# A change to a kernel

A Trainium2 kernel in Tile. Each change is traced through the code before it is run; then its result is given, and at the end why.

## The inputs

From the reference program:

~~~python
D_MODEL = 1024
BATCH = 1
SEQ = 512
DEPTH = 2
N_CONV_LAYERS = DEPTH // 2
N_ATTN_LAYERS = DEPTH - N_CONV_LAYERS
N_HEADS = 8
HEAD_DIM = D_MODEL // (2 * N_HEADS)
V_HEAD_DIM = 2 * HEAD_DIM
CONV_WIDTH = 31
FFN_CONV_WIDTH = 3
D_FF = ((8 * D_MODEL // 3 + 255) // 256) * 256
N_BUCKETS = 32
MAX_DISTANCE = 128
MAX_EXACT = N_BUCKETS // 2
Q_BLOCK = 128
EPS = 1e-6
DEPTH_2 = 1
A_HEADS = 8
A_HEAD_DIM = 64
A_WIDTH = A_HEADS * A_HEAD_DIM
IDX_HEADS = 4
IDX_DIM = 64
TOPK_MAX = 256
B_HEADS = 8
B_NOPE_DIM = 64
B_ROPE_DIM = 32
B_QK_DIM = B_NOPE_DIM + B_ROPE_DIM
B_V_DIM = 64
B_WIDTH = B_HEADS * B_V_DIM
Q_LORA = 256
KV_LORA = 128
ROPE_THETA = 10000.0
REL_BUCKETS = 32
REL_MAX_DIST = 128
N_BRANCHES = 2
D_FF_2 = 4 * D_MODEL
NEG_INF = -1e30
IN_SIZES = (A_WIDTH, A_HEAD_DIM, A_HEAD_DIM, IDX_HEADS * IDX_DIM, IDX_DIM, IDX_HEADS,
            Q_LORA, KV_LORA, B_ROPE_DIM, N_BRANCHES * D_MODEL)
D_IN = sum(IN_SIZES)
_drawn_inputs = setup_inputs
def setup_inputs(seed=0):
    out = dict(first_inputs(seed))
    for name, value in second_inputs(seed + 1).items():
        if name != "x":
            out[name + "_2"] = value
    return out
def setup_inputs(seed=0):
    import zlib
    import numpy as np
    out = dict(_drawn_inputs(seed))
    spreads = {}
    factors = {'cm_b1': 4.041,
     'cm_ln_b': 3.046,
     'lam': 3.021,
     'ffn_dwb': 3.052,
     'attn_norm_g_2': 7.311,
     'b_gate_2': 8.0,
     'q_latent_norm_g_2': 8.0,
     'kv_latent_norm_g_2': 8.0,
     'mlp_norm_g_2': 4.028,
     'final_norm_g_2': 2.769}
    for name, (base, spread) in spreads.items():
        noise = np.random.default_rng([zlib.crc32(name.encode()), seed]).standard_normal(out[name].shape)
        drawn = base * np.exp(spread * noise) if base else spread * noise
        out[name] = __import__('jax').numpy.asarray(drawn.astype(out[name].dtype))
    for name, factor in factors.items():
        out[name] = (out[name] * factor).astype(out[name].dtype)
    return out
~~~

## The kernel

This version passes the check below. Parts that the changes do not touch are left out, as marked.

~~~python
from contextlib import ExitStack
import itertools
import math
import concourse.bass as bass
import concourse.tile as tile
from concourse import mybir
from concourse._compat import with_exitstack
F32 = mybir.dt.float32
F32R = mybir.dt.float32r
BF16 = mybir.dt.bfloat16
I32 = mybir.dt.int32
AF = mybir.ActivationFunctionType
ALU = mybir.AluOpType
AX = mybir.AxisListType
PSUM = bass.MemoryType.PSUM
DRAM = bass.MemoryType.DRAM
S = 512
D = 1024
NT = 4
DFF = 2816
NF = DFF // 128
CW = 31
EPS = 1e-6
NEG = -1e30
SENT = -3.0e38
THR = [0, 1, 2, 3, 4, 5, 6, 7, 8, 9, 10, 11, 12, 13, 14, 15,
       16, 19, 21, 24, 27, 31, 35, 40, 46, 52, 59, 67, 77, 87, 99, 113]
LINIT = 0.8 - 0.6 * math.exp(-0.3 * 1)
PE_TAPS = [7, 3, 3, 7, 11, 19, 19, 22]
POOL_TAPS = [2, 3, 3, 1, 5, 0, 2, 2]
START_PAIRS = 3
START_POOL = False
START_GROUPS = [(0, 1), (1, 1), (2, 2), (4, 2), (6, 2)]
DELAY = 18
CONV_MOD = (2, 3, 5, 7)
FFN_MOD = ()
FFN_RATE = 2
INS = ['x', 'mod_w', 'mod_b', 'norm_g', 'cm_b2', 'lam', 'rel_bias', 'positions_2', 'rel_bias_2', 'final_norm_g_2']
class Pair:
    def __init__(self, his, los):
        self.his, self.los = his, los
    def hi(self, k, a=0, b=S):
        return self.his[k // 2][:, k % 2, a:b]
    def lo(self, k, a=0, b=S):
        return self.los[k // 2][:, k % 2, a:b]
class Builder:
    def __init__(self, ctx, tc, t):
        self.tc, self.nc, self.t = tc, tc.nc, t
        E = ctx.enter_context
        self.gp = E(tc.tile_pool(name="g", bufs=48))
        self.cp = E(tc.tile_pool(name="c", bufs=1))
        self.smp = E(tc.tile_pool(name="sm", bufs=24))
        self.pp = E(tc.tile_pool(name="ps", bufs=8, space=PSUM))
        self.dp = E(tc.tile_pool(name="dr", bufs=1, space=DRAM))
        self.uid = 0
        self.pieces = {}
        self.specs, self.aux, _ = piece_list()
        self.n_dma = self.n_split = self.n_got = 0
        self.la, self.ld = 3, 5
        self.bg = []
        self.late = []
        self.delay = DELAY
        self.bgrate = 0
        self.hi_dve = 0
        self.lo_pool = False
        self.branch = False
    def nm(self, p):
        self.uid += 1
        return f"{p}{self.uid}"
    def G(self, shape, dt=F32, n="g"):
        return self.gp.tile(shape, dt, tag="g", name=self.nm(n))
    def C(self, shape, dt=F32, n="c"):
        return self.cp.tile(shape, dt, tag=self.nm("ct"), name=self.nm(n))
    def SM(self, w, dt=F32, n="sm"):
        return self.smp.tile([128, w], dt, tag="sm", name=self.nm(n))
    def PS(self, shape=None, n="ps", dt=F32):
        return self.pp.tile(shape or [128, 512], dt, tag="ps", name=self.nm(n))
    def wap(self, off, shape):
        k, n = shape[1], shape[2]
        return self.t['w_all'][off:off + 128 * k * n].rearrange("(p k n) -> p k n", p=128, k=k)
    def _dma(self):
        i = self.n_dma
        key, shape, off = self.specs[i]
        raw = self.G(shape, n="wr")
        self.nc.sync.dma_start(out=raw, in_=self.wap(off, shape))
        self.pieces[i] = raw
        self.n_dma += 1
# ... lines 88 to 101 left out
    def ahead(self, n=None):
        while self.n_split < min(self.n_got + (self.la if n is None else n), len(self.specs)):
            self._split()
        while self.n_dma < min(self.n_got + self.ld, len(self.specs)):
            self._dma()
    def get(self, key):
        i = self.n_got
        assert self.specs[i][0] == key, (self.specs[i][0], key)
        self.n_got += 1
        self.ahead()
        self.tick()
        return self.pieces.pop(i)
    def tick(self, n=None):
        for _ in range(self.bgrate if n is None else n):
            if self.late and self.late[0][1] <= 0:
                try:
                    next(self.late[0][2])
                except StopIteration:
                    self.late.pop(0)
            for e in self.late:
                e[1] -= 1
            while self.bg:
                try:
                    next(self.bg[0][1])
                    break
                except StopIteration:
                    self.bg.pop(0)
    def finish(self, tag):
        while any(b[0] == tag for b in self.bg):
            t, g = self.bg.pop(0)
            for _ in g:
                pass
        while any(e[0] == tag for e in self.late):
            for _ in self.late.pop(0)[2]:
                pass
    def col(self, name):
        a, n = COLS[name]
        return self.colt[:, a:a + n]
    def rstd(self, ss, n, w=1):
        sd = self.SM(w)
        self.nc.scalar.activation(out=sd, in_=ss, func=AF.Sqrt, scale=1.0 / n, bias=self.eps)
        r = self.SM(w)
        self.nc.vector.reciprocal(out=r, in_=sd)
        return r
    def mm3(self, ps, lh, ll, rh, rl, start, stop):
        mm = self.nc.tensor.matmul
        mm(ps, lh, rh, start=start, stop=False)
        mm(ps, lh, rl, start=False, stop=False)
        mm(ps, ll, rh, start=False, stop=stop)
    def up_mm(self, ps, w, h, a=0, b=S, nk=8, m=128):
        wh, wl = w
        for k in range(nk):
            self.mm3(ps[:m, a:b], wh[:, k, :m], wl[:, k, :m], h.hi(k, a, b), h.lo(k, a, b), k == 0, k == nk - 1)
    def newpair(self, nk, n="h"):
        return Pair([self.G([128, 2, S], F32R, n=n + "h") for _ in range((nk + 1) // 2)],
                    [self.G([128, 2, S], F32R, n=n + "l") for _ in range((nk + 1) // 2)])
    def mac_pool(self, acc, src, s, first=False):
        nc, n = self.nc, src.shape[-1]
        p = acc if first else self.G([128, n], n="mp")
        nc.gpsimd.tensor_tensor(out=p, in0=src, in1=s.to_broadcast([128, n]), op=ALU.mult)
        if not first:
            nc.gpsimd.tensor_tensor(out=acc, in0=acc, in1=p, op=ALU.add)
# ... lines 164 to 167 left out
        def load(k):
            r = self.G([128, 1024], n="mraw")
            nc.sync.dma_start(out=r, in_=t['mod_w'][l, k * 128:(k + 1) * 128, j * 1024:(j + 1) * 1024])
            raws.append(r)
# ... lines 172 to 193 left out
    def mod_end(self, l, j, kind, g, acc, gb):
        nc = self.nc
        if kind == 'col':
# ... lines 197 to 199 left out
            yield
            self.mod[l, j] = self.mod_fin(ps, l, j, g, 0, 8)
        else:
            for hf in range(2):
# ... lines 204 to 206 left out
                nc.vector.tensor_mul(gb[:, hf * 512:hf * 512 + 512], ps, gb[:, hf * 512:hf * 512 + 512])
            self.mod[l, j] = gb
        yield
    def mod_fin(self, ps, l, j, g, k0, n, o=None):
        nc = self.nc
        if o is None:
            o = self.C([128, 8], n="mcol")
        oo = o[:, k0:k0 + n]
        nc.vector.tensor_add(oo, ps, self.col(('mb', l, j))[:, k0:k0 + n])
        if g is not None:
            nc.vector.scalar_tensor_tensor(out=oo, in0=oo, scalar=1.0, in1=g[:, k0:k0 + n], op0=ALU.add, op1=ALU.mult)
        return o
    def sumsq(self, src, ss, n=1024):
        self.nc.scalar.activation(out=self.junk[:, :n], in_=src, func=AF.Square, accum_out=ss)
    def xr_of(self, tok, spill=True):
        nc = self.nc
        ss = self.SM(1)
        self.sumsq(self.x[tok], ss)
        r = self.rstd(ss, D)
        xr = self.G([128, 1024], n="xr")
        nc.vector.tensor_scalar(out=xr, in0=self.x[tok], scalar1=r, scalar2=None, op0=ALU.mult)
        if spill:
            nc.scalar.dma_start(out=self.xd[tok * 128:tok * 128 + 128, :], in_=self.x[tok])
        self.x[tok] = None
        self.xsrc[tok] = self.xd if spill else self.t['x'][0]
        return xr
    def reload(self):
        for tok in range(NT):
            if self.x[tok] is None:
                self.x[tok] = self.G([128, D], n="x")
                self.nc.scalar.dma_start(out=self.x[tok], in_=self.xsrc[tok][tok * 128:tok * 128 + 128, :])
    def transp(self, src, nb=8):
        out = []
        for q in range((nb + 3) // 4):
            ps = self.PS([128, 4, 128])
            for i in range(min(4, nb - 4 * q)):
                k = 4 * q + i
                self.nc.tensor.transpose(ps[:, i, :], src[:, k * 128:(k + 1) * 128], self.ident)
            out.append(ps)
        return out
    def evac_mod(self, ps, tok, h, A, sh):
        nc = self.nc
        hf = self.G([128, 8, 128], n="hf")
        for k in range(8):
            nc.scalar.activation(out=hf[:, k, :], in_=ps[k // 4][:, k % 4, :], func=AF.Identity,
                                 scale=A[:, k:k + 1], bias=sh[:, k:k + 1])
        self.put(hf, tok, h)
    def put(self, hf, tok, h):
        nc = self.nc
        s = slice(tok * 128, tok * 128 + 128)
        for q in range(4):
            nc.vector.tensor_copy(h.his[q][:, :, s], hf[:, 2 * q:2 * q + 2, :])
            nc.vector.tensor_sub(h.los[q][:, :, s], hf[:, 2 * q:2 * q + 2, :], h.his[q][:, :, s])
    def evac_gain(self, ps, tok, h, g):
        hf = self.G([128, 8, 128], n="hf")
        for k in range(8):
            gk = g[:, k:k + 1] if g.shape[1] > 1 else g[:, 0:1]
            self.nc.scalar.activation(out=hf[:, k, :], in_=ps[k // 4][:, k % 4, :], func=AF.Copy, scale=gk)
        self.put(hf, tok, h)
    def post_norm(self, tok, y0, ps1, gb):
        nc = self.nc
        ss = self.SM(2)
        junk = self.junk[:, 0:512]
        nc.scalar.activation(out=junk, in_=y0, func=AF.Square, accum_out=ss[:, 0:1])
        nc.scalar.activation(out=junk, in_=ps1, func=AF.Square, accum_out=ss[:, 1:2])
        s1 = self.SM(1)
        nc.vector.tensor_add(s1, ss[:, 0:1], ss[:, 1:2])
        r = self.rstd(s1, D)
# ... lines 275 to 277 left out
        nc.vector.tensor_add(self.x[tok], self.x[tok], tmp)
    def down(self, act, nk, key, half0, chain, T, E, tail=4, bias=None, early=False, tokens=None):
        nc = self.nc
        pk = list(range(0, nk, 2))
        def mm(ps, tok, w, k0, n):
            a, b = tok * 128, tok * 128 + 128
            for i in range(n):
                k = k0 + i
                self.mm3(ps, act.hi(k, a, b), act.lo(k, a, b), w[0][:, i, :], w[1][:, i, :],
                         k == 0 and bias is None, k == nk - 1)
        def begin(ps, half):
            if bias is not None:
                for i, bt in enumerate(bias):
                    nc.tensor.matmul(ps, self.ones1r, bt[:, half * 512:half * 512 + 512], start=i == 0, stop=False)
        if early:
            self.reload()
        ps = [self.PS(n="acc") for _ in range(NT)]
        if tokens:
            la, self.la = self.la, 0
            rate, self.bgrate = self.bgrate, 0
            ws = [self.get((key, 0, k0)) for k0 in pk]
            self.bgrate = rate
            for tok in range(NT):
                tokens(tok)
                self.la = min(la, tok)
# ... lines 303 to 307 left out
                if tok > 1:
                    self.tick(2 * rate)
        else:
            for k0 in pk:
                w = self.get((key, 0, k0))
                for tok in range(NT):
                    if k0 == 0:
                        begin(ps[tok], 0)
# ... lines 316 to 318 left out
        self.reload()
        ps = [self.PS(n="acc") for _ in range(NT)]
        head, tl = pk[:-tail], pk[-tail:]
        if head:
            for k0 in head:
                w = self.get((key, 1, k0))
                for tok in range(NT):
                    if k0 == 0:
                        begin(ps[tok], 1)
                    mm(ps[tok], tok, w, k0, min(2, nk - k0))
        ws = [(self.get((key, 1, k0)), k0, min(2, nk - k0)) for k0 in tl]
        def part(tok, a, b):
            if not head and a == 0:
                begin(ps[tok], 1)
            for w, k0, n in ws[a:b]:
                mm(ps[tok], tok, w, k0, n)
# ... lines 335 to 348 left out
        chain(3, ps[3])
    def down8(self, act, key, chain, T, E, bias=None, pre=None):
        nc = self.nc
        la, self.la = self.la, 0
        rate, self.bgrate = self.bgrate, 0
        ws = [self.get((key, 0, k0)) for k0 in range(0, 8, 2)]
        self.bgrate = rate
        for tok in range(NT):
            if pre:
                while not pre(tok):
                    yield
            a, b = tok * 128, tok * 128 + 128
            ps = []
            for half in range(2):
                p = self.PS(n="acc")
                ps.append(p)
                if half and not tok:
                    ws += [self.get((key, 1, k0)) for k0 in range(0, 8, 2)]
                if bias is not None:
                    for i, bt in enumerate(bias):
                        nc.tensor.matmul(p, self.ones1r, bt[:, half * 512:half * 512 + 512], start=i == 0, stop=False)
                for k in range(8):
                    w = ws[half * 4 + k // 2]
                    self.mm3(p, act.hi(k, a, b), act.lo(k, a, b), w[0][:, k % 2, :], w[1][:, k % 2, :],
                             k == 0 and bias is None, k == 7)
                    if k == 5 and half == 1 and tok:
                        T(tok - 1)
                        E(tok - 1)
                    if k < 7:
                        yield
                self.tick(rate)
            if tok == NT - 1:
                self.la = la
                self.ahead()
            chain(tok, *ps)
            yield
    def start_units(self, units, h, T, E, nA=4, first=2):
        ps = []
        for i in range(nA):
            key, m, post = units[i]
            w = self.get(key)
            p = self.PS(n="up")
            ps.append((w, p, m, post))
            self.up_mm(p, w, h, 0, 256, m=m)
            if i == 0 and first == 2:
                T(2)
                E(2)
            if i == (2 if first == 2 else 1):
                T(3)
                E(3)
        for w, p, m, post in ps:
            self.up_mm(p, w, h, 256, 512, m=m)
            post(p)
        self.units(units[nA:], h)
    def units(self, units, h):
        for key, m, post in units:
            w = self.get(key)
            p = self.PS(n="up")
            self.up_mm(p, w, h, m=m)
            post(p)
GATE_ORDER = [8, 9, 10, 11, 12, 13, 14, 15, 0, 1, 2, 3, 4, 5, 6, 7]
def piece_list():
    P, lay, aux = [], [], {}
    off = [0]
    def add(key, shape, fn):
        P.append((key, shape, off[0]))
        lay.append(fn)
        off[0] += shape[0] * shape[1] * shape[2]
    def up(key, w, cols, nk=8):
        def fn(i):
            v = w(i).reshape(nk, 128, -1).transpose(1, 0, 2)
            return [v[:, :, c0:c0 + n] for c0, n in cols]
        add(key, [128, nk, sum(n for _, n in cols)], fn)
    def down(key, w, nk):
        for half in range(2):
            for k0 in range(0, nk, 2):
                n = min(2, nk - k0)
                add((key, half, k0), [128, n, 512], lambda i, k0=k0, n=n, half=half: [
                    w(i)[k0 * 128:(k0 + n) * 128, half * 512:half * 512 + 512].reshape(n, 128, 512).transpose(1, 0, 2)])
    W = START_PAIRS * 128
# ... lines 429 to 431 left out
    for j in range(START_PAIRS, 8):
        up(('w1', 'a', j), lambda i: i['cm_w1'][0], [(j * 128, 128)])
        up(('w1', 'g', j), lambda i: i['cm_w1'][0], [(1024 + j * 128, 128)])
    down('w2', lambda i: i['cm_w2'][0], 8)
    def ffn(l):
        for j in range(NF):
            up(('fi', l, 'g', j), lambda i: i['ffn_w_in'][l], [(j * 128, 128)])
            up(('fi', l, 'v', j), lambda i: i['ffn_w_in'][l], [(DFF + j * 128, 128)])
        down(('fo', l), lambda i: i['ffn_w_out'][l], NF)
# ... lines 441 to 447 left out
    def wi(i):
        return i['w_in_2'][0]
# ... lines 450 to 456 left out
    def uq(i, a, e):
        return [i['w_uq_2'][0].reshape(2, 128, 8, 96)[:, :, :, a:e].transpose(1, 0, 2, 3).reshape(128, 2, 8 * (e - a))]
# ... lines 459 to 486 left out
COL_VECS = [('c', 8, lambda i: i['c'][0]), ('n00', 8, lambda i: i['norm_g'][0, 0]),
# ... lines 488 to 501 left out
COLS, NCOL = {}, 0
# ... lines 503 to 506 left out
def layout(inputs):
    import numpy as np
    P, aux, lay = piece_list()
    parts = []
    for fn in lay:
        v = fn(inputs)
        parts.append(np.ascontiguousarray(v[0] if len(v) == 1 else np.concatenate(v, axis=-1)).reshape(-1))
    d = {n: np.ascontiguousarray(inputs[n]) for n in INS}
    d['w_all'] = np.concatenate(parts)
    d['cols'] = np.ascontiguousarray(np.concatenate([f(inputs).reshape(n, 128).T for _, n, f in COL_VECS], axis=1))
    d.update(_consts())
    return d
class Stop(Exception):
    pass
@with_exitstack
def tile_model(ctx, tc, t, out, stop=None):
    b = Builder(ctx, tc, t)
    with tc.manual_schedule():
        try:
            program(b, t, out, stop)
        except Stop:
            pass
def program(b, t, out, stop):
    nc = b.nc
    ng = t['norm_g']
    def dump():
        b.reload()
        for tok in range(NT):
            nc.sync.dma_start(out=out[0, tok * 128:tok * 128 + 128, :], in_=b.x[tok])
        raise Stop
# ... lines 537 to 547 left out
    b.xd = b.dp.tile([S, D], F32, name="xd")
    b.mod = {}
    b.cact = b.C([128, 8], n="cact")
    nc.scalar.activation(out=b.cact, in_=b.col('c'), func=AF.Silu)
# ... lines 552 to 557 left out
    def m_load(k0, nk):
        for c in (1, 0):
            for r in range(nk):
                off, shape = b.aux['m0', c, k0, r]
                raws[c, k0, r] = b.G(shape, n="mraw")
                nc.sync.dma_start(out=raws[c, k0, r], in_=b.wap(off, shape))
    def m_acc(k0, nk):
        ac = accs[k0] = b.G([128, 2, nk * 128], n="macc")
        for k in range(8):
            for c in (1, 0):
                w = raws[c, k0, k // (8 // nk)][:, k % (8 // nk), :]
                if not c and START_POOL:
                    b.mac_pool(ac[:, 0, :], w, b.cact[:, k:k + 1], not k)
                elif not k:
                    nc.vector.tensor_scalar(out=ac[:, c, :], in0=w, scalar1=b.cact[:, 0:1], scalar2=None, op0=ALU.mult)
                else:
# ... lines 574 to 576 left out
    def m_fin(k0, nk):
        ps = b.PS([128, 2, nk])
        for c in (1, 0):
            for i in range(nk):
                nc.tensor.matmul(ps[:, c, i:i + 1], accs[k0][:, c, i * 128:i * 128 + 128], b.ones[:, 0:1],
                                 start=True, stop=True)
        b.mod_fin(ps[:, 1, :], 0, 1, b.col('n00'), k0, nk, A0)
        b.mod_fin(ps[:, 0, :], 0, 0, None, k0, nk, sh0)
    def h_t(k):
        ps = b.PS([128, 4, 128])
        for tok in range(NT):
            nc.tensor.transpose(ps[:, tok, :], xrs[tok][:, k * 128:k * 128 + 128], b.ident)
        return ps
    def h_evac(k, ps):
        p = ps.rearrange("p a c -> p (a c)")
        hf = b.G([128, 512], n="hf")
        nc.scalar.activation(out=h.hi(k), in_=p, func=AF.Identity, scale=A0[:, k:k + 1], bias=sh0[:, k:k + 1])
        nc.scalar.activation(out=hf, in_=p, func=AF.Identity, scale=A0[:, k:k + 1], bias=sh0[:, k:k + 1])
        nc.vector.tensor_sub(h.lo(k), hf, h.hi(k))
    cb1, cdwb, lng, lnb = b.col('b1'), b.col('dwb'), b.col('lng'), b.col('lnb')
# ... lines 597 to 599 left out
    def diags(js):
        for j in js:
            dg[j] = []
            for k in range(PE_TAPS[j]):
                if k % 8 == 0:
                    dg[j].append((b.G([128, 8, 128], F32R, n="dh"), b.G([128, 8, 128], F32R, n="dl")))
                for tt, d in zip((taph, tapl), dg[j][k // 8]):
                    nc.scalar.activation(out=d[:, k % 8, :], in_=b.ident, func=AF.Copy,
                                         scale=tt[:, k * 8 + j:k * 8 + j + 1].bitcast(F32))
                if k % 2:
                    yield
            yield
    b.la, b.ld, b.lo_pool = 0, 0, True
    m_load(*START_GROUPS[0])
    b.x = [b.G([128, D], n="x") for i in range(NT)]
    b.xsrc = {}
    for tok in range(NT):
        nc.sync.dma_start(out=b.x[tok], in_=t['x'][0, tok * 128:tok * 128 + 128, :])
    for _ in m_acc(*START_GROUPS[0]):
        pass
    xrs = [b.xr_of(tok, spill=False) for tok in range(NT)]
    b._dma()
    m_load(*START_GROUPS[1])
# ... lines 623 to 631 left out
    def steps(n):
        for _ in range(n):
            next(gemv, None)
# ... lines 635 to 647 left out
        def mms(i0, i1):
            for i in range(i0, i1):
                b.mm3(acc[i], wh[:, 0, i * 128:i * 128 + 128], wl[:, 0, i * 128:i * 128 + 128], h.hi(k), h.lo(k),
                      k == 0, k == 7)
# ... lines 652 to 666 left out
    b.la, b.ld, b.lo_pool = 3, 5, False
    b2 = []
    brow = b.G([1, 1024], n="b2")
    nc.sync.dma_start(out=brow, in_=t['cm_b2'][0:1])
    for i in range(2):
        b2.append(b.G([1, 1024], F32R, n="b2s"))
    nc.vector.tensor_copy(b2[0], brow)
    nc.vector.tensor_sub(b2[1], brow, b2[0])
    z = [b.G([128, 2, S], n="z") for _ in range(4)]
    u, zp, pz = {}, {}, {}
    def glu(j, pa, pg):
        sg = b.G([128, 512], n="sg")
        nc.scalar.activation(out=sg, in_=pg, func=AF.Sigmoid, bias=cb1[:, 8 + j:9 + j])
        uf, uh, ul = b.G([128, CW - 1 + S], n="u"), b.G([128, CW - 1 + S], F32R, n="uh"), b.G([128, CW - 1 + S], F32R, n="ul")
        nc.vector.memset(uf[:, 0:CW - 1], 0.0)
        nc.vector.scalar_tensor_tensor(out=uf[:, CW - 1:], in0=pa, scalar=cb1[:, j:j + 1], in1=sg,
                                       op0=ALU.add, op1=ALU.mult)
        nc.scalar.copy(uh, uf)
        nc.vector.tensor_sub(ul, uf, uh)
        u[j] = (uf, uh, ul)
    def conv_pe(j):
        n = PE_TAPS[j]
        uf, uh, ul = u[j]
        zp[j] = b.PS(n="zp")
        for k in range(n):
            dh, dl = dg[j][k // 8]
            b.mm3(zp[j], dh[:, k % 8, :], dl[:, k % 8, :], uh[:, k:k + S], ul[:, k:k + S], k == 0, k == n - 1)
        dg.pop(j)
        k = CW - 1
        pz[j] = b.G([128, 512], n="pz")
        nc.scalar.activation(out=pz[j], in_=uf[:, k:k + S], func=AF.Identity, scale=taps[:, k * 8 + j:k * 8 + j + 1],
                             bias=cdwb[:, j:j + 1])
        k = CW - 2 - POOL_TAPS[j]
        nc.scalar.activation(out=z[j // 2][:, j % 2, :], in_=uf[:, k:k + S], func=AF.Copy, scale=taps[:, k * 8 + j:k * 8 + j + 1])
        for k in range(CW - 1 - POOL_TAPS[j], CW - 1):
            b.mac_pool(pz[j], uf[:, k:k + S], taps[:, k * 8 + j:k * 8 + j + 1])
    def conv_dve(j):
        uf = u[j][0]
        zz = z[j // 2][:, j % 2, :]
        pend = [zz, zp[j]]
        ks = list(range(PE_TAPS[j], CW - 2 - POOL_TAPS[j]))
        for i, k in enumerate(ks):
            a = pend[i % 2]
            nc.vector.scalar_tensor_tensor(out=a, in0=uf[:, k:k + S], scalar=taps[:, k * 8 + j:k * 8 + j + 1], in1=a,
                                           op0=ALU.mult, op1=ALU.add)
        nc.vector.tensor_add(zz, zz, zp.pop(j))
        nc.vector.tensor_add(zz, zz, pz.pop(j))
        u.pop(j)
    dgen = diags([4, 5, 6, 7])
    rb = rel_biases(b, t)
    b.bg = [(k, b.mod_chunk(*a, act=CONV_MOD)) for k, a in [
        ('m02', (0, 2, 'bc', ng[0, 1])), ('m04', (0, 4, 'col', b.col('n02'))), ('m03', (0, 3, 'col'))]]
    glu(0, acc[0], acc[START_PAIRS])
    for j in range(8):
        b.tick(3)
        next(rb, None)
        if START_PAIRS + j < 8:
            q = START_PAIRS + j
            pa, pg = b.PS(n="up"), b.PS(n="up")
            b.up_mm(pa, b.get(('w1', 'a', q)), h)
            if j == 0:
                for i in range(1, START_PAIRS):
                    glu(i, acc[i], acc[START_PAIRS + i])
                del acc
                for _ in ex:
                    pass
                conv_pe(0)
            b.up_mm(pg, b.get(('w1', 'g', q)), h)
        next(rb, None)
        for _ in range(6):
            next(dgen, None)
        b.tick(3)
        if j < 7:
            conv_pe(j + 1)
        conv_dve(j)
        b.tick(3)
        if START_PAIRS + j < 8:
            glu(q, pa, pg)
    b.lo_pool = True
    b.ahead(4)
    b.lo_pool = False
    b.branch = True
    for _ in rb:
        pass
    a_ = b.newpair(8)
    mv = b.C([128, NT, 2], n="mv")
    lsd, lrs, lnbias = b.SM(4), b.SM(4), b.SM(4)
    pst = {}
    for tok in range(NT):
        s = slice(tok * 128, tok * 128 + 128)
        pst[tok] = []
        st = b.SM(12)
        for q in range(2):
            p = b.PS([128, 4, 128])
            for i in range(4):
                k = 4 * q + i
                nc.tensor.transpose(p[:, i, :], z[k // 2][:, k % 2, s], b.ident)
            pst[tok].append(p)
            nc.vector.bn_stats(out=st[:, q * 6:q * 6 + 6], in_=p.rearrange("p a c -> p (a c)"))
        nc.vector.bn_aggr(out=mv[:, tok, :], in_=st.rearrange("p (a c) -> p a c", c=6))
        nc.scalar.activation(out=lsd[:, tok:tok + 1], in_=mv[:, tok, 1:2], func=AF.Sqrt, bias=b.eps)
    nc.vector.reciprocal(out=lrs, in_=lsd)
    zn = {}
    def ln_norm(tok):
        zn[tok] = b.G([128, 1024], n="zn")
        for q in range(2):
            nc.vector.tensor_scalar(out=zn[tok][:, q * 512:q * 512 + 512], in0=pst[tok][q].rearrange("p a c -> p (a c)"),
                                    scalar1=mv[:, tok, 0:1], scalar2=lrs[:, tok:tok + 1], op0=ALU.subtract, op1=ALU.mult)
        pst.pop(tok)
    def ln_put(tok):
        pb = b.transp(zn.pop(tok))
        hf = b.G([128, 8, 128], n="hf")
        for k in range(8):
            nc.scalar.activation(out=hf[:, k, :], in_=pb[k // 4][:, k % 4, :], func=AF.Silu,
                                 scale=lng[:, k:k + 1], bias=lnb[:, k:k + 1])
        b.put(hf, tok, a_)
    def ln_tok(tok):
        if tok == 0:
            ln_norm(0)
            ln_norm(1)
            ln_put(0)
            ln_norm(2)
            ln_put(1)
            ln_norm(3)
        elif tok < 3:
            ln_put(tok + 1)
        return True
    if stop == 'conf_in':
        dump()
    sk1, bias2 = b.rb
    y0 = {}
    def half0(tok, ps):
        if tok % 2 == 0:
            y0[-1] = b.G([128, 2, 512], n="y0")
        y0[tok] = y0[-1][:, tok % 2, :]
        nc.scalar.copy(y0[tok], ps)
    xr, tp = {}, {}
    def mk_chain(gb):
        def chain(tok, ps):
            b.post_norm(tok, y0.pop(tok), ps, gb())
            xr[tok] = b.xr_of(tok)
        return chain
    def chain8(gb):
        def chain(tok, ps0, ps1):
            b.post_norm(tok, ps0, ps1, gb())
            xr[tok] = b.xr_of(tok)
        return chain
    def T(tok):
        tp[tok] = b.transp(xr.pop(tok))
    def T_keep(tok):
        tp[tok] = b.transp(xr[tok])
    def ffn(l, fin):
        dw, dwb = b.col(('dw', l)), b.col(('dwb', l))
        inter = Pair([], [])
        pend = {}
        def conv3(ps, j):
            if j < NF:
                pend[-1] = b.G([128, 2, 512], n="fc")
            o = pend[-1][:, j // NF, :]
            nc.scalar.activation(out=o, in_=ps, func=AF.Identity, scale=dw[:, 88 + j:89 + j], bias=dwb[:, j:j + 1])
            nc.vector.scalar_tensor_tensor(out=o[:, 1:], in0=ps[:, :S - 1], scalar=dw[:, 44 + j:45 + j], in1=o[:, 1:],
                                           op0=ALU.mult, op1=ALU.add)
            nc.vector.scalar_tensor_tensor(out=o[:, 2:], in0=ps[:, :S - 2], scalar=dw[:, j:j + 1], in1=o[:, 2:],
                                           op0=ALU.mult, op1=ALU.add)
            return o
        def post_g(j):
            def f(ps):
                o = conv3(ps, j)
                nc.scalar.activation(out=o, in_=o, func=AF.Silu)
                pend[j] = o
            return f
        def post_v(j):
            def f(ps):
                o = conv3(ps, NF + j)
                g = pend.pop(j)
                nc.vector.tensor_mul(o, o, g)
                if j % 2 == 0:
                    inter.his.append(b.G([128, 2, S], F32R, n="ih"))
                    inter.los.append(b.G([128, 2, S], F32R, n="il"))
                nc.scalar.copy(inter.hi(j), o)
                nc.vector.tensor_sub(inter.lo(j), o, inter.hi(j))
            return f
        units = []
        for j in range(NF):
            units.append((('fi', l, 'g', j), 128, post_g(j)))
            units.append((('fi', l, 'v', j), 128, post_v(j)))
        return units, inter
    def run_ffn(l, E, h, bg, rate, chain, T2, E2):
        units, inter = ffn(l, None)
        b.bg += bg
        b.bgrate = rate
        b.start_units(units, h, T, E, first=3)
        b.down(inter, NF, ('fo', l), half0, chain, T2, E2)
    b.finish('m02')
    b.bgrate = FFN_RATE
    h = b.newpair(8)
    def E_mod(h, l, ja, js):
        def E(tok):
            if tok == 0:
                b.finish(f'm{l}{ja}')
                b.finish(f'm{l}{js}')
            b.evac_mod(tp.pop(tok), tok, h, b.mod[l, ja], b.mod[l, js])
        return E
    E = E_mod(h, 0, 4, 3)
    b.reload()
    for _ in b.down8(a_, 'w2', chain8(lambda: b.mod[0, 2]), T, E, bias=b2, pre=ln_tok):
        pass
    if stop == 'conf':
        dump()
    def lam_gen():
        lamt = b.G([128, 256], n="lamt")
        nc.sync.dma_start(out=lamt, in_=t['lam'][0].rearrange("a d -> (a d)").partition_broadcast(128))
        yield
        yield
        lp = b.SM(2)
        junk = b.G([128, 64], n="junk")
        for i in range(2):
            nc.vector.tensor_mul(junk, lamt[:, 128 * i:128 * i + 64], lamt[:, 128 * i + 64:128 * i + 128])
            nc.vector.reduce_sum(lp[:, i:i + 1], junk, axis=AX.X)
        le = b.SM(2)
        nc.scalar.activation(out=le, in_=lp, func=AF.Exp)
        b.nlam = nlam = b.C([128, 1], n="nlam")
        nc.vector.scalar_tensor_tensor(out=nlam, in0=le[:, 0:1], scalar=-1.0, in1=le[:, 1:2], op0=ALU.mult, op1=ALU.add)
        nc.vector.tensor_scalar(out=nlam, in0=nlam, scalar1=-LINIT, scalar2=None, op0=ALU.add)
        yield
    mods = [('lam', lam_gen()), ('m05', b.mod_chunk(0, 5, 'bc', ng[0, 3])), ('m12', b.mod_chunk(1, 2, 'bc', ng[1, 1])),
            ('m11', b.mod_chunk(1, 1, 'col', b.col('n10'))), ('m10', b.mod_chunk(1, 0, 'col')),
            ('m14', b.mod_chunk(1, 4, 'col', b.col('n12'))), ('m13', b.mod_chunk(1, 3, 'col')),
            ('m15', b.mod_chunk(1, 5, 'bc', ng[1, 3]))]
    holder = {}
    def E_kv(tok):
        if tok == 0:
            holder['kv'] = b.newpair(8)
        b.evac_gain(tp.pop(tok), tok, holder['kv'], b.col('kvg'))
    run_ffn(0, E, h, mods, FFN_RATE, mk_chain(lambda: b.mod[0, 5]), T_keep, E_kv)
    if stop == 'ffn0':
        dump()
    nlam = b.nlam
    b.finish('m15')
    hkv, hq = holder['kv'], b.newpair(8)
    E_q = E_mod(hq, 1, 1, 0)
    v = [b.G([128, 1024], n="v") for _ in range(NT)]
    for half in range(2):
        la, b.la = b.la, 0
        ws = [b.get(('wv', half, k0)) for k0 in range(0, 8, 2)]
        b.la = la
        for tok in range(NT):
            p = b.PS(n="v")
            a, e = tok * 128, tok * 128 + 128
            for k in range(8):
                w = ws[k // 2]
                b.mm3(p, hkv.hi(k, a, e), hkv.lo(k, a, e), w[0][:, k % 2, :], w[1][:, k % 2, :], k == 0, k == 7)
# ... lines 919 to 924 left out
            else:
                T(tok)
                E_q(tok)
                b.ahead(tok)
    o = [b.G([128, 1024], n="o") for _ in range(NT)]
    oss = [b.C([128, 8], n="oss") for _ in range(NT)]
    kt, qt, bt = {}, {}, {}
    for q in range(2):
# ... lines 933 to 952 left out
    def attn1_s(hd, qb):
# ... lines 954 to 956 left out
        for c in range(2):
# ... lines 958 to 960 left out
            sc.append(p)
        m = b.SM(4)
        nm = b.SM(2)
        rs = b.SM(4)
        pt = b.G([128, 2, 512], n="p")
        bts = bt[hd][:, 128:256] if qb == 0 else bt[hd]
# ... lines 967 to 973 left out
        for c in range(2):
            if nf:
                nc.scalar.activation(out=pt[:, c, :nf], in_=sc[c][:, :nf], func=AF.Exp, bias=nm[:, c:c + 1],
                                     accum_out=rs[:, c:c + 1])
            nc.scalar.activation(out=pt[:, c, nf:n], in_=pt[:, c, nf:n], func=AF.Exp, bias=nm[:, c:c + 1],
                                 accum_out=rs[:, 2 + c:3 + c])
        tot = b.SM(2)
        if nf:
            nc.vector.tensor_add(tot, rs[:, 0:2], rs[:, 2:4])
        else:
            tot = rs[:, 2:4]
        ri = b.SM(2)
        nc.vector.reciprocal(out=ri, in_=tot)
        cf = b.SM(1)
        nc.vector.scalar_tensor_tensor(out=cf, in0=tot[:, 0:1], scalar=ri[:, 1:2], in1=nlam, op0=ALU.mult, op1=ALU.mult)
        nc.vector.scalar_tensor_tensor(out=pt[:, 0, :n], in0=pt[:, 1, :n], scalar=cf, in1=pt[:, 0, :n],
                                       op0=ALU.mult, op1=ALU.add)
        return pt, ri
    def attn1_t(hd, qb, pt):
        p = b.PS([128, 4, 128], n="aT")
        for kb in range(qb + 1):
            nc.tensor.transpose(p[:, kb, :], pt[:, 0, kb * 128:kb * 128 + 128], b.ident)
        at = b.G([128, 4, 128], n="at")
        nc.scalar.copy(at[:, :qb + 1, :], p[:, :qb + 1, :])
        return at
    def attn1_v(hd, qb, at, ri):
        p = b.PS([128, 128], n="pv")
        for kb in range(qb + 1):
            nc.tensor.matmul(p, at[:, kb, :], v[kb][:, hd * 128:hd * 128 + 128], start=kb == 0, stop=kb == qb)
        oo = o[qb][:, hd * 128:hd * 128 + 128]
        nc.scalar.activation(out=oo, in_=p, func=AF.Copy, scale=ri[:, 0:1])
        nc.scalar.activation(out=b.junk[:, 0:128], in_=p, func=AF.Square, scale=ri[:, 0:1], accum_out=oss[qb][:, hd:hd + 1])
# ... lines 1006 to 1021 left out
    for _ in proj(0):
        pass
    todo = [(hd, qb) for hd in range(6) for qb in range(4)]
    todo += [(6, 0), (6, 1), (7, 0), (6, 2), (7, 1), (6, 3), (7, 2), (7, 3)]
# ... lines 1026 to 1029 left out
    E = E_mod(h, 1, 4, 3)
    def done(j):
        hd, tok = todo[j]
        if hd < 7:
            return
        if tok == 0:
            holder['oc'] = b.newpair(8)
            b.reload()
            fillers.append(b.down8(holder['oc'], 'wo', chain8(lambda: b.mod[1, 2]), T, E, pre=lambda tok: age.get(tok, 0) >= 12))
        r = b.rstd(oss[tok], 128, w=8)
        nc.vector.tensor_tensor(out=o[tok].rearrange("p (h e) -> p h e", e=128),
# ... lines 1041 to 1043 left out
    def advance():
        for tok in age:
            age[tok] += 1
            if age[tok] == 6:
                b.evac_gain(b.transp(o[tok]), tok, holder['oc'], sg)
        while fillers:
            try:
                next(fillers[0])
                return
            except StopIteration:
                fillers.pop(0)
    fillers = [proj(hd) for hd in range(1, 8)]
    def fill(i, part):
        n = (112 * (2 * i + part + 1)) // 52 - (112 * (2 * i + part)) // 52 if i < 26 else 4
        for _ in range(n):
            advance()
# ... lines 1060 to 1065 left out
    def E_b2(tok):
        if tok == 0:
            holder['h2'] = b.newpair(8)
        b.evac_gain(tp.pop(tok), tok, holder['h2'], ang2)
    run_ffn(1, E, h, [('rope', rope_tables(b, t))], 1, mk_chain(lambda: b.mod[1, 5]), T, E_b2)
    if stop == 'ffn1':
        dump()
    second(b, t, out, stop, T, tp, xr, holder, E_b2, bias2, pipeline, bgt, qlg, kvl, mlg, dump, half0)
def second(b, t, out, stop, T, tp, xr, holder, E_b2, bias2, pipeline, bgt, qlg, kvl, mlg, dump, half0):
    nc = b.nc
    h2 = holder['h2']
    b.finish('rope')
    cm, (sin_t, cos_t) = b.cm, b.trig
    ident16 = b.C([128, 128], BF16, n="ident16")
    nc.vector.tensor_copy(ident16, b.ident)
    SWAP = [(j + 16) % 32 for j in range(32)]
    def G2(n):
        g = b.G([128, 2, 512], n=n)
        return [g[:, 0, :], g[:, 1, :]]
# ... lines 1085 to 1090 left out
    def p_ikak(ps):
        nc.scalar.copy(ikt[0:64, :], ps[0:64, :])
        nc.vector.tensor_copy(ikt[64:128, :], ps[0:64, :])
        nc.scalar.copy(akt[0:64, :], ps[64:128, :])
        nc.vector.tensor_copy(akt[64:128, :], ps[64:128, :])
    def p_mix(ps):
        nc.scalar.copy(mix[0:100, :], ps[0:100, :])
        sw = b.G([128, 512], n="sw")
        nc.vector.stream_shuffle(sw[64:96, :], mix[64:96, :], SWAP)
        nc.vector.tensor_mul(krope[64:96, :], mix[64:96, :], cos_t[64:96, :])
        nc.vector.tensor_mul(sw[64:96, :], sw[64:96, :], sin_t[64:96, :])
        nc.vector.tensor_add(krope[64:96, :], krope[64:96, :], sw[64:96, :])
    def cp(dst, scale=1.0):
        def f(ps):
            nc.scalar.activation(out=dst, in_=ps, func=AF.Copy, scale=scale)
        return f
# ... lines 1107 to 1111 left out
    def latent(src, g, n, dst):
        pb = b.PS(n="lat")
        sq = [b.G([128, 512], n="sq") for _ in src]
        for i, s in enumerate(src):
            nc.scalar.activation(out=sq[i], in_=s, func=AF.Square)
        yield
        for i, s in enumerate(src):
            nc.tensor.matmul(pb, b.ones, sq[i], start=i == 0, stop=i == len(src) - 1)
        R = b.G([128, 512], n="R")
        nc.scalar.activation(out=R, in_=pb, func=AF.Sqrt, scale=1.0 / n, bias=b.eps)
        nc.vector.reciprocal(out=R, in_=R)
        for i, s in enumerate(src):
            nc.vector.scalar_tensor_tensor(out=s, in0=s, scalar=g[:, i:i + 1], in1=R, op0=ALU.mult, op1=ALU.mult)
            nc.scalar.copy(dst.hi(i), s)
# ... lines 1126 to 1138 left out
    b.units([(('in', 'aq', 0), 128, cp(aqt[0], 0.125))], h2)
    av = b.G([128, NT, 64], n="av")
    iw = b.C([128, NT, 4], n="iw")
    ps = b.PS([128, NT, 128])
    for tok in range(NT):
        nc.tensor.transpose(ps[:, tok, 0:100], mix[0:100, tok * 128:tok * 128 + 128], b.ident[0:100, 0:100])
    nc.vector.tensor_copy(av, ps[:, :, 0:64])
    nc.vector.tensor_scalar(out=iw, in0=ps[:, :, 96:100], scalar1=0.5, scalar2=None, op0=ALU.mult)
    def kv_up():
        wh, wl = b.get('ukv')
        for j in range(4):
# ... lines 1150 to 1155 left out
            yield
        for tok in range(NT):
            a, e = tok * 128, tok * 128 + 128
            p = b.PS(n="vb")
# ... lines 1160 to 1163 left out
    def qn_up():
        wh, wl = b.get('uqn')
        for j in range(4):
            p = b.PS(n="uq")
            for k in range(2):
                b.mm3(p, wh[:, k, j * 128:j * 128 + 128], wl[:, k, j * 128:j * 128 + 128], cn.hi(k), cn.lo(k), k == 0, k == 1)
            nc.scalar.copy(qh[j][0:64, 0, :], p[0:64, :])
            nc.vector.tensor_copy(qh[j][0:64, 1, :], p[64:128, :])
            yield
# ... lines 1173 to 1188 left out
    def unit_gen(key, act, post, nk=8):
        w = b.get(key)
        p = b.PS(n="unit")
        for k in range(nk):
            b.mm3(p, w[0][:, k, :], w[1][:, k, :], act.hi(k), act.lo(k), k == 0, k == nk - 1)
            if k < nk - 1:
                yield
        post(p)
        yield
    def alternate(x, y, n):
        for _ in x:
            for _ in range(n):
                next(y, None)
        for _ in y:
            pass
    msk = {}
    mska = b.G([128, 3, 512], BF16, n="msk")
    def select():
        for qb in range(1, NT):
            n = (qb + 1) * 128
            wk2 = b.G([128, 2, 512], n="wk")
# ... lines 1210 to 1225 left out
            for r in range(16):
                m8 = b.SM(8)
                nc.vector.max(out=m8, in_=wk[:, :n])
                nc.vector.match_replace(out=wk[:, :n], in_to_replace=m8, in_values=wk[:, :n], imm_value=SENT)
# ... lines 1230 to 1237 left out
    alternate(kv_up(), unit_gen(('in', 'aq', 1), h2, cp(aqt[1], 0.125)), 1)
    b.tick(4)
    alternate(qn_up(), unit_gen(('in', 'aq', 2), h2, cp(aqt[2], 0.125)), 2)
    b.tick(4)
    alternate(qr_up(), unit_gen(('in', 'aq', 3), h2, cp(aqt[3], 0.125)), 4)
    b.bgrate = 0
    ob = G2("ob") + G2("ob")
    SCB = 96 ** -0.5
    def mla_s(hd, qb):
# ... lines 1247 to 1251 left out
        pt = pt2[:, 0, :]
        m, mf = b.SM(1), b.SM(1)
        if qb:
            nc.vector.reduce_max(mf, sc[:, :n - 128], axis=AX.X)
        nc.vector.tensor_tensor_reduce(out=pt[:, n - 128:n], in0=sc[:, n - 128:n], in1=cm, scale=1.0,
                                       scalar=mf if qb else -3.0e38, op0=ALU.add, op1=ALU.max, accum_out=m)
        nm = b.SM(1)
        nc.vector.tensor_scalar(out=nm, in0=m, scalar1=-SCB, scalar2=None, op0=ALU.mult)
        rs = b.SM(2)
# ... lines 1261 to 1288 left out
        nc.vector.reciprocal(out=ri, in_=rs)
        return pt2, ri
    def att_t(hd, qb, pt2):
        p = b.PS([128, 4, 128], n="aT")
        for kb in range(qb + 1):
            nc.tensor.transpose(p[:, kb, :], pt2[:, 0, kb * 128:kb * 128 + 128], b.ident)
        at = pt2[:, 1, :].rearrange("p (a c) -> p a c", c=128)
        nc.vector.tensor_copy(at[:, :qb + 1, :], p[:, :qb + 1, :])
        return at
    def mk_v(val, od):
        def f(hd, qb, at, ri):
            p = b.PS([128, 64], n="pv")
            for kb in range(qb + 1):
                nc.tensor.matmul(p, at[:, kb, :], val(kb, hd), start=kb == 0, stop=kb == qb)
            nc.scalar.activation(out=od[qb][:, hd * 64:hd * 64 + 64], in_=p, func=AF.Copy, scale=ri)
        return f
    hb = b.C([128, 16], n="hb")
    nc.vector.tensor_scalar(out=hb, in0=bgt, scalar1=0.5, scalar2=None, op0=ALU.mult)
    def gate(j):
        def f(ps):
            if j % 2 == 0:
                gates[j // 2] = b.G([128, 2, 512], n="gate")
            nc.scalar.activation(out=gates[j // 2][:, j % 2, :], in_=ps, func=AF.Tanh, scale=0.5, bias=hb[:, j:j + 1])
        return f
    def branch_b(j):
        def f(ps):
            g = gates[4 + j // 2][:, j % 2, :]
            nc.vector.scalar_tensor_tensor(out=g, in0=g, scalar=1.0, in1=ps, op0=ALU.add, op1=ALU.mult)
        return f
# ... lines 1318 to 1323 left out
    def cmaj(tok, src, dst):
        ps = b.transp(src[tok], 4)[0]
        a = slice(tok * 128, tok * 128 + 128)
        hf = b.G([128, 4, 128], n="hf")
        nc.scalar.copy(hf, ps)
        for q in range(2):
            nc.vector.tensor_copy(dst.his[q][:, :, a], hf[:, 2 * q:2 * q + 2, :])
            nc.vector.tensor_sub(dst.los[q][:, :, a], hf[:, 2 * q:2 * q + 2, :], dst.his[q][:, :, a])
    def advance():
        for kt in age:
            age[kt] += 1
            if age[kt] == 3:
                cmaj(kt[1], ob if kt[0] == 'm' else oa, yb if kt[0] == 'm' else ya[0])
        while fillers:
            try:
                next(fillers[0])
                return
            except StopIteration:
                fillers.pop(0)
    def s_of(kind, hd, qb):
        if kind == 'd' and not oa:
            oa.extend(G2("oa") + G2("oa"))
        if kind == 'd' and qb and qb not in msk:
            while qb not in msk:
                b.tick(1)
        return (mla_s if kind == 'm' else dsa_s)(hd, qb)
    def v_of(kind, hd, qb, at, ri):
        vals[kind](hd, qb, at, ri)
    def done(j):
        kind, hd, qb = todo[j]
        if hd == 7:
            if kind == 'd' and not ya:
                ya.append(b.newpair(4, n="ya"))
            age[kind, qb] = 0
    plan = [3.4] * 32 + [1.6] * 40
    owed = [0.0]
    def fill(i, part):
        owed[0] += plan[i] / 2
        while owed[0] >= 1:
            owed[0] -= 1
            advance()
        b.tick(1)
# ... lines 1366 to 1378 left out
    def half_add(tok, ps):
        nc.vector.tensor_add(b.x[tok][:, 0:512], b.x[tok][:, 0:512], ps)
    def chain3(tok, ps0, ps1):
        half_add(tok, ps0)
        nc.vector.tensor_add(b.x[tok][:, 512:], b.x[tok][:, 512:], ps1)
        xr[tok] = b.xr_of(tok)
    def E3(tok):
        if tok == 0:
            holder['h3'] = b.newpair(8)
        b.evac_gain(tp.pop(tok), tok, holder['h3'], mlg)
    b.reload()
    for _ in b.down8(mg, 'wout', chain3, T, E3):
# ... lines 1391 to 1397 left out
        def mk(j):
            def f(ps):
                r = b.G([128, 512], n="r")
                nc.scalar.activation(out=r, in_=ps, func=AF.Relu)
                nc.vector.scalar_tensor_tensor(out=r, in0=ps, scalar=0.0, in1=r, op0=ALU.max, op1=ALU.mult)
                if j % 2 == 0:
                    inter.his.append(b.G([128, 2, S], F32R, n="ih"))
                    inter.los.append(b.G([128, 2, S], F32R, n="il"))
                nc.scalar.copy(inter.hi(j), r)
                nc.vector.tensor_sub(inter.lo(j), r, inter.hi(j))
            return f
        return [(('f1', q * 16 + j), 128, mk(j)) for j in range(16)]
    def none(*a):
        pass
    def add1(tok, ps):
        nc.vector.tensor_add(b.x[tok][:, 512:], b.x[tok][:, 512:], ps)
    def final(tok, ps):
        add1(tok, ps)
        ss = b.SM(1)
        b.sumsq(b.x[tok], ss)
        r = b.rstd(ss, D)
        y = b.G([128, 1024], n="y")
        nc.vector.scalar_tensor_tensor(out=y, in0=b.x[tok], scalar=r, in1=fg, op0=ALU.mult, op1=ALU.mult)
        nc.sync.dma_start(out=out[0, tok * 128:tok * 128 + 128, :], in_=y)
    inter = Pair([], [])
    b.start_units(relu2(0, inter), h3, T, E3, first=3)
# ... lines 1424 to 1427 left out
def rope_tables(b, t):
# ... lines 1429 to 1440 left out
    MAGIC = 12582912.0
# ... lines 1442 to 1464 left out
def rel_biases(b, t):
# ... lines 1466 to 1490 left out
    ps = b.PS()
# ... lines 1492 to 1495 left out
    fd1 = b.dp.tile([8, 384], F32, name="fd1")
    nc.sync.dma_start(out=fd1, in_=f1)
    yield
    sk1 = b.dp.tile([8, 128, 384], F32, name="sk1")
# ... lines 1500 to 1503 left out
    ps = b.PS()
# ... lines 1505 to 1508 left out
    fd2 = b.dp.tile([8, 1024], F32, name="fd2")
    nc.sync.dma_start(out=fd2, in_=f2)
    yield
    sk2 = b.dp.tile([8, 128, 640], F32, name="sk2")
    nc.sync.dma_start(out=sk2, in_=fd2[:, 0:640].unsqueeze(1).to_broadcast([8, 128, 640]))
    yield
    bias2 = b.dp.tile([8, S, S], F32, name="bias2")
# ... lines 1516 to 1535 left out
        ps = b.PS([128, 1])
# ... lines 1537 to 1557 left out
def _consts():
    import numpy as np
    d = np.arange(511, -1, -1)
    bucket = np.searchsorted(np.array(THR), d, side='right') - 1
    oh2 = (bucket[None, :] == np.arange(32)[:, None]).astype(np.float32)
    oh1 = oh2[:, 256:].copy()
    oh1[31] -= 1.0
    invf = np.float32(10000.0) ** (-np.arange(0, 32, 2, dtype=np.float32) / np.float32(32))
    p = np.arange(128)
    rope = np.stack([invf[p % 16], np.where(p % 32 < 16, -1.0, 1.0)], 1).astype(np.float32)
    return {'k_ident': np.eye(128, dtype=np.float32), 'k_onehot': np.concatenate([oh1, oh2], 1),
            'k_rope': np.ascontiguousarray(rope)}
def build(nc, arrays, stop=None):
    t = {}
    for name, a in arrays.items():
        t[name] = nc.dram_tensor(f"in_{name}_dram", a.shape, mybir.dt.from_np(a.dtype), kind="ExternalInput").ap()
    out = nc.dram_tensor("out_0_dram", (1, 512, 1024), F32, kind="ExternalOutput").ap()
    with tile.TileContext(nc) as tc:
        tile_model(tc, t, out, stop)
def kernel(**inputs):
    import numpy as np
    import concourse.bacc as bacc
    from concourse.bass_utils import run_bass_kernel_spmd
    nc = bacc.Bacc("TRN2", target_bir_lowering=False, num_devices=1)
    arrays = layout(inputs)
    build(nc, arrays)
    r = run_bass_kernel_spmd(nc, [{f"in_{n}_dram": a for n, a in arrays.items()}], core_ids=[0])
    return r.results[0]["out_0_dram"]
~~~

## The check

Each version is built for the chip and then run in the instruction-level simulator with its race detector on. The run must end, and the outputs must be finite and agree with the reference within bounds. A version can fail by a data race, a semaphore race, a deadlock, NaN or inf, wrong values, a read of memory that it has not written, or a refusal by the build. The simulator fills memory that was never written with NaN and refuses most reads of bytes that still belong to an earlier tile. Tile gives a tile its slot at its first write; tiles of one tag take their slots in the order in which the code first writes them, while other ready work may be reordered; a deadlock over slots is found when the kernel is built. The race detector takes semaphore waits and drains, with what follows from them, as order. Queue order serves between TensorE's matmuls and transposes, except in the row-tile case below; on another engine it does not order a compute instruction's write after an earlier compute instruction's read, whatever the distance. It also counts as data races, when nothing orders them, two engines on one PSUM bank and 32-partition quadrant, reads included; two matmuls from different row tiles of one tiling mode into one bank and quadrant; and two Pool instructions in which different Q7 cores both read or both write the same 16 partitions, the cores being counted from each operand's start partition. A wait on an engine's compute instruction covers its earlier compute instructions. Most reads of SBUF or PSUM bytes last written under another tensor's name are refused, padding included.

## Change 1, to the kernel above

~~~diff
--- before.py
+++ after.py
@@ -35,6 +35,7 @@
 CONV_MOD = (2, 3, 5, 7)
 FFN_MOD = ()
 FFN_RATE = 2
+TICKS = [2, 2, 2, 2, 3]
 INS = ['x', 'mod_w', 'mod_b', 'norm_g', 'cm_b2', 'lam', 'rel_bias', 'positions_2', 'rel_bias_2', 'final_norm_g_2']
 class Pair:
     def __init__(self, his, los):
@@ -718,7 +719,7 @@
         ('m02', (0, 2, 'bc', ng[0, 1])), ('m04', (0, 4, 'col', b.col('n02'))), ('m03', (0, 3, 'col'))]]
     glu(0, acc[0], acc[START_PAIRS])
     for j in range(8):
-        b.tick(3)
+        b.tick(TICKS[0])
         next(rb, None)
         if START_PAIRS + j < 8:
             q = START_PAIRS + j
@@ -735,11 +736,11 @@
         next(rb, None)
         for _ in range(6):
             next(dgen, None)
-        b.tick(3)
+        b.tick(TICKS[1])
         if j < 7:
             conv_pe(j + 1)
         conv_dve(j)
-        b.tick(3)
+        b.tick(TICKS[2])
         if START_PAIRS + j < 8:
             glu(q, pa, pg)
     b.lo_pool = True
@@ -750,9 +751,9 @@
         pass
     a_ = b.newpair(8)
     mv = b.C([128, NT, 2], n="mv")
-    lsd, lrs, lnbias = b.SM(4), b.SM(4), b.SM(4)
-    pst = {}
-    for tok in range(NT):
+    lsd, lrs = b.SM(4), b.SM(4)
+    pst, zn = {}, {}
+    def ln_stat(tok):
         s = slice(tok * 128, tok * 128 + 128)
         pst[tok] = []
         st = b.SM(12)
@@ -765,9 +766,9 @@
             nc.vector.bn_stats(out=st[:, q * 6:q * 6 + 6], in_=p.rearrange("p a c -> p (a c)"))
         nc.vector.bn_aggr(out=mv[:, tok, :], in_=st.rearrange("p (a c) -> p a c", c=6))
         nc.scalar.activation(out=lsd[:, tok:tok + 1], in_=mv[:, tok, 1:2], func=AF.Sqrt, bias=b.eps)
-    nc.vector.reciprocal(out=lrs, in_=lsd)
-    zn = {}
+        b.tick(TICKS[3])
     def ln_norm(tok):
+        nc.vector.reciprocal(out=lrs[:, tok:tok + 1], in_=lsd[:, tok:tok + 1])
         zn[tok] = b.G([128, 1024], n="zn")
         for q in range(2):
             nc.vector.tensor_scalar(out=zn[tok][:, q * 512:q * 512 + 512], in0=pst[tok][q].rearrange("p a c -> p (a c)"),
@@ -782,14 +783,20 @@
         b.put(hf, tok, a_)
     def ln_tok(tok):
         if tok == 0:
+            ln_stat(0)
+            ln_stat(1)
             ln_norm(0)
             ln_norm(1)
             ln_put(0)
+            ln_stat(2)
+            ln_stat(3)
+            ln_put(1)
+        elif tok == 1:
             ln_norm(2)
-            ln_put(1)
             ln_norm(3)
-        elif tok < 3:
-            ln_put(tok + 1)
+            ln_put(2)
+        elif tok == 2:
+            ln_put(3)
         return True
     if stop == 'conf_in':
         dump()
@@ -857,7 +864,6 @@
         b.bgrate = rate
         b.start_units(units, h, T, E, first=3)
         b.down(inter, NF, ('fo', l), half0, chain, T2, E2)
-    b.finish('m02')
     b.bgrate = FFN_RATE
     h = b.newpair(8)
     def E_mod(h, l, ja, js):
@@ -869,8 +875,9 @@
         return E
     E = E_mod(h, 0, 4, 3)
     b.reload()
-    for _ in b.down8(a_, 'w2', chain8(lambda: b.mod[0, 2]), T, E, bias=b2, pre=ln_tok):
-        pass
+    for i, _ in enumerate(b.down8(a_, 'w2', chain8(lambda: b.finish('m02') or b.mod[0, 2]), T, E, bias=b2, pre=ln_tok)):
+        if i % TICKS[4] == 0:
+            b.tick(1)
     if stop == 'conf':
         dump()
     def lam_gen():
~~~

### Trace

1. Hunks in order.
 - `TICKS = [2, 2, 2, 2, 3]`: a new constant.
 - The conv loop calls `b.tick(2)` three times per trip instead of `b.tick(3)`. This moves background modulation work (tag "g" tiles, tag "ps" banks).
 - `lnbias` goes; `zn` is created beside `pst`; the statistics loop becomes `ln_stat(tok)` (two PSUM tiles, `st`, `mv`, `lsd`), with `b.tick(2)` at its end.
 - `ln_norm` takes a `[128,1]` reciprocal into its own `lrs` column.
 - `ln_tok` is re-ordered over tok 0, 1, 2.
 - The early `b.finish('m02')` goes and is called inside the `chain8` lambda.
 - The `down8` driver ticks once at every third yield.

2. Conv ticks. The explicit total falls from 8·9 = 72 to 8·6 = 48. `tick` only runs `next` on the late and bg generators, so fewer ticks leave more for later. Is any result taken before it exists? The consumers of m04 and m03 are in `E_mod`, whose tok 0 branch calls `b.finish` for both before `b.mod[l, ja]` is read. The consumer of m02 is the lambda. Both finish first, so the order is kept.

3. The lambda. `lambda: b.finish('m02') or b.mod[0, 2]`: `finish` has no return statement, so it gives None and the dictionary entry is returned. It drains bg while any entry carries the tag, then late from the front while any entry carries it. `mod_end` stores `self.mod[l, j] = gb` before its last yield, so the entry exists when the late generator is exhausted. On tok 1..3 the tag is absent and the call does nothing. The body of `mod_chunk` is partly left out; the printed lists and `finish` cover the order.

4. Can `finish` or `tick` enter a generator that is already running? `ln_stat` ticks and the chain run inside the `down8` generator, which is iterated by the plain `for i, _` loop and is not in `b.bg` or `b.late` here. The driver's tick runs after `down8` has yielded. No bg generator is on the stack, so there is no re-entry.

5. Order of `a_`. Trip tok 0: stat 0, stat 1, norm 0, norm 1, put 0, stat 2, stat 3, put 1. tok 1: norm 2, norm 3, put 2. tok 2: put 3. tok 3: nothing. `down8` calls `pre(tok)` before its matmuls read columns tok·128 to tok·128+128. Columns 0 and 1 are written at trip 0, 2 at trip 1, 3 at trip 2, each no later than its reader. `pre` returns True on every path, so `while not pre(tok)` ends after one call and no function runs twice.

6. Statistics. `ln_norm(0)` reads `lsd[:, 0:1]`, written by the Sqrt in `ln_stat(0)`; `mv[:, 0, :]` by `bn_aggr`. For tok 2 both stats precede `ln_norm(2)` by a trip. `lrs[:, tok:tok+1]` is written just before the `tensor_scalar` that takes it as scalar2. The Trainium skill, in "VectorE: DVE Perf Modes", warns that the pipeline drain does not make a same-engine read of a `[P,1]` statistic safe. Here the reciprocal's output and the operand are the same column of a tracked tile, and Tile records that read-after-write, so a wait exists. `mv` and `lrs` are both fp32, so the two pointer scalars share a dtype. No column is read unwritten; `lnbias` had no writer or reader in the printed lines.

7. PSUM banks, eight slots. Does a slot need a reader that comes later in the program? At tok 0: stat 0 and 1 hold 4; norm 0 and 1 free 4; put 0 uses 2 and frees them; stat 2 and 3 hold 4; put 1 makes 6, then 4; `down8` adds `ps0` and `ps1`, making 6. A 'col' `mod_end` can hold one bank across its yield, making 7. During put 1 the same count is 4+2+1 = 7.

8. If m02 is unfinished at chain(0): 6 banks are held, and the 'bc' end takes a bank per `hf`, each read by its `tensor_mul` in the same pass. Even with both alive, 8 fits. m04's end cannot hold a bank beside it, since only `late[0]` is advanced and m02 was queued first.

9. At tok 1: norm 2 and 3 free the four held banks before put 2 takes 2. Then `ps0`, `ps1` and T(0)'s two make 4, plus one for the m04 or m03 end: 5. Could slots rotate, so that an early held bank blocks the ninth tile? The opening phase keeps six `acc` banks live while `h_t` takes a fresh bank for each later k; strict rotation would not serve that. Any free slot is used, and step 7's counts decide.

10. Conv phase with moved ticks: `pa`, `pg`, `zp[j]`, `zp[j+1]` are 4, `rel_biases` adds about one and a background end one or two: at most 7. At j = 0, four `acc` banks remain after `glu(0)`, plus `pa`; a late end must first count down its delay of 18. Fits.

11. Slots of "g", 48 of them. `z` (4) now lives until `ln_stat(3)`, after `b.reload()` has written x (4). Up to that point, at most: x 4, z 4, a_ 8, split weights 4 pieces × 2 = 8, raw pieces 5, b2 2, zn 2, hf 1, gb 1 = 35, leaving at least 13 for `mod_chunk` raws and accumulators, whose count is left out. `h` is not yet written.

12. Later, at tok 1: x 3, a_ 8, weights 16 + 5, b2 2, zn[3] 1, xr 1, gb 1 = 37. `E(0)` finishes m04 and m03 before `h` takes 8, so h, at 45, and hf at 46 do not meet the modulation raws. The old order also kept zn[3] across trip 1, so this peak is unchanged; the new early one is below it before the raws. No exhaustion shows.

13. Was `z` safe from reuse? Its last readers are the transposes in `ln_stat(3)`; Tile releases a tile after all accessors, so x and a_ cannot land on it. Tag "sm": `lsd`, `lrs` plus short-lived `st`, `ss`, `s1`, `sd`, `r` are far under 24.

14. Collisions. `bn_stats` on VectorE reads a bank whose four transposes on TensorE precede it within one tile, and pst[2] and pst[3] lie in banks of their own while `down8` accumulates in others. Two live tiles never share a bank, and same-bank pairs of two engines within a tile are ordered by Tile. The interleaved modulation matmuls write their own banks, so no `start` flag of theirs clears the bits of `ps0` or `ps1`.

15. Forecast. The riskiest new access is the read of `b.mod[0, 2]` in `post_norm` with its end possibly still queued while four `pst` banks are held. `finish('m02')` closes the value, and `pst` 4 + `ps` 2 + 2 = 8 closes the banks. The remaining doubt is the left-out slot use of `mod_chunk` beside the longer-lived `z`. No fault was found; the version is expected to pass.

Verdict before the run: it passes the check (chance of passing: 86 in 100).

### Result

The version passed the check.

## Why change 1 passed

A near version deadlocked:

~~~text
DeadlockException: Deadlock detected!
Tile ps385_3320 (needed by I-3321, InstMatmult from kernel.py::764) is waiting for a slot of tag 'ps' of pool 'ps' (bufs=8); all of that tag's slots are held by ps372_3254, ps373_3260, ps376_3272, ps377_3278, ps380_3290, ps381_3296, ps382_3302, ps384_3314.
If the tiles on a line above must be live at the same time, raise bufs= for their tag or give some of them another tag.
  line 1585, in kernel: build(nc, arrays)
  line 1577, in build: with tile.TileContext(nc) as tc:
~~~

From that version to this one:

~~~diff
--- before.py
+++ after.py
@@ -752,7 +752,7 @@
     a_ = b.newpair(8)
     mv = b.C([128, NT, 2], n="mv")
-    lsd, lrs, lnbias = b.SM(4), b.SM(4), b.SM(4)
-    pst = {}
-    for tok in range(NT):
+    lsd, lrs = b.SM(4), b.SM(4)
+    pst, zn = {}, {}
+    def ln_stat(tok):
         s = slice(tok * 128, tok * 128 + 128)
         pst[tok] = []
@@ -765,10 +765,9 @@
             pst[tok].append(p)
             nc.vector.bn_stats(out=st[:, q * 6:q * 6 + 6], in_=p.rearrange("p a c -> p (a c)"))
-        b.tick(TICKS[3])
         nc.vector.bn_aggr(out=mv[:, tok, :], in_=st.rearrange("p (a c) -> p a c", c=6))
         nc.scalar.activation(out=lsd[:, tok:tok + 1], in_=mv[:, tok, 1:2], func=AF.Sqrt, bias=b.eps)
-    nc.vector.reciprocal(out=lrs, in_=lsd)
-    zn = {}
+        b.tick(TICKS[3])
     def ln_norm(tok):
+        nc.vector.reciprocal(out=lrs[:, tok:tok + 1], in_=lsd[:, tok:tok + 1])
         zn[tok] = b.G([128, 1024], n="zn")
         for q in range(2):
@@ -785,12 +784,18 @@
     def ln_tok(tok):
         if tok == 0:
+            ln_stat(0)
+            ln_stat(1)
             ln_norm(0)
             ln_norm(1)
             ln_put(0)
+            ln_stat(2)
+            ln_stat(3)
+            ln_put(1)
+        elif tok == 1:
             ln_norm(2)
-            ln_put(1)
             ln_norm(3)
-        elif tok < 3:
-            ln_put(tok + 1)
+            ln_put(2)
+        elif tok == 2:
+            ln_put(3)
         return True
     if stop == 'conf_in':
~~~

The tight place is the PSUM tag of eight slots while LayerNorm statistics wait for `ln_norm`. Each `ln_stat` writes two tiles, and they stay live until the `tensor_scalar` lines of `ln_norm` read them. `ln_tok` keeps only two tokens open: after `ln_norm(0)`, `ln_norm(1)` and `ln_put(0)` it calls `ln_stat(2)` and `ln_stat(3)`, so four banks are held. `ln_put(1)` adds two and releases them; `down8` then adds two. A modulation bank held over a tick makes seven.

The near version ran `for tok in range(NT):` over all statistics with `b.tick(TICKS[3])` inside. Eight statistics tiles alone fill the tag. The message shows eight holders, with ps385 waiting for a TensorE write. By the numbering, ps372, ps373, ps376, ps377, ps380, ps381 and ps384 are likely statistics tiles, ps382 a modulation bank taken in a tick, and ps385 the last statistics tile. That is nine tiles for eight slots, and `ln_norm` comes only after the loop. The kernel before the change had the same loop without a tick, so its eight fitted exactly.

The deciding rule, that every live tile of a tag needs its own slot, is in the message. The new `reciprocal` per column lets `ln_norm(0)` run before the later statistics exist.

On a chip. No chip run of this version is shown, and a pass in the simulator leaves that open.

The trace in hindsight. The forecast was right. Step 7 decided it: it counts 4, 6, 4, 6 banks, and 7 with a modulation bank across its yield; recounted, this holds. Steps 8 and 10 rest on left-out lines of `mod_chunk` and `mod_end`: the order in which ends are queued, the banks of the 'bc' end and the delay. Steps 11 and 12 leave the modulation raws uncounted; their printed sums, 35 and 37, are right. The pass settles that the "g" and "ps" tags suffice for this build and that the `finish('m02')` call yields a usable value. The trace did not name the arrangement that fails, all four statistics open across a tick.

To carry over. When background ticks that may take a PSUM tile are put into a loop whose tiles stay live to its end, add the loop's live tiles to those of the background generator and compare with `bufs`; here four open tokens need eight before any tick.
